# A change to a kernel

A Trainium2 kernel in Tile. Each change is traced through the code before it is run; then its result is given, and at the end why.

## The inputs

From the reference program:

~~~python
D_MODEL = 2048
BATCH = 1
SEQ = 256
DEPTH = 1
DEC_BATCH = 8
DEC_SEQ = 1
PAST_LEN = 2048
PAGE_SIZE = 128
D_MIX = 2 * D_MODEL
D_CONV_GRP = D_MIX // 4
D_SSM = D_MIX - D_CONV_GRP
HEAD_DIM = 64
N_SSM_HEADS = D_SSM // HEAD_DIM
N_SSM_GROUPS = 8
HEADS_PER_GROUP = N_SSM_HEADS // N_SSM_GROUPS
D_STATE = 128
SSM_CONV_W = 4
CONV_MOD_W = 31
CHUNK = 128
D_XBC = D_SSM + 2 * N_SSM_GROUPS * D_STATE
D_IN_PROJ = 2 * D_CONV_GRP + D_SSM + D_XBC + N_SSM_HEADS
D_FF = 5632
PLE_DIM = 256
EPS = 1e-6
kernel_name = "hymba_conformer_ssd_macaron_step"
~~~

The reference program's inputs, by name, type and shape:

~~~text
x_prompt: float32 [1, 256, 2048]
x_sample: float32 [8, 1, 2048]
state_conv_mod: float32 [1, 8, 30, 1024]
state_ssm_conv: float32 [1, 8, 3, 5120]
state_ssm: float32 [1, 8, 48, 64, 128]
p_prompt: float32 [1, 1, 256, 256]
p_sample: float32 [1, 8, 1, 256]
norm_ffn1_pre: float32 [1, 2048]
w_ffn1_gate: float32 [1, 2048, 5632]
w_ffn1_up: float32 [1, 2048, 5632]
w_ffn1_down: float32 [1, 5632, 2048]
norm_ffn1_post: float32 [1, 2048]
norm_mix_pre: float32 [1, 2048]
w_in: float32 [1, 2048, 10288]
conv_mod_w: float32 [1, 31, 1024]
conv_mod_b: float32 [1, 1024]
conv_mod_ln_g: float32 [1, 1024]
conv_mod_ln_b: float32 [1, 1024]
ssm_conv_w: float32 [1, 4, 5120]
ssm_conv_b: float32 [1, 5120]
dt_bias: float32 [1, 48]
a_log: float32 [1, 48]
d_skip: float32 [1, 48]
ssm_norm_g: float32 [1, 3072]
w_out: float32 [1, 4096, 2048]
norm_mix_post: float32 [1, 2048]
norm_ffn2_pre: float32 [1, 2048]
w_ffn2_gate: float32 [1, 2048, 5632]
w_ffn2_up: float32 [1, 2048, 5632]
w_ffn2_down: float32 [1, 5632, 2048]
norm_ffn2_post: float32 [1, 2048]
norm_ple_pre: float32 [1, 2048]
w_ple_gate: float32 [1, 2048, 2048]
w_ple_proj: float32 [1, 256, 2048]
norm_ple_post: float32 [1, 2048]
~~~

## The kernel

This version passes the check below.

~~~python
from collections import deque
from contextlib import ExitStack, nullcontext
import concourse.bass as bass
import concourse.tile as tile
from concourse import mybir
from concourse._compat import with_exitstack
from concourse.masks import make_identity
F32 = mybir.dt.float32
F32R = mybir.dt.float32r
AF = mybir.ActivationFunctionType
ALU = mybir.AluOpType
AX = mybir.AxisListType
LN_EXP = "natural_log_exp_and_others"
TABLES = {
    AF.Silu: "silu_and_others", AF.Sigmoid: "sigmoid_and_others", AF.Exp: LN_EXP, AF.Ln: LN_EXP,
}
P = 128
NP_ = 256
NS = 8
T = NP_ + NS
DM = 2048
KD = DM // P
FF = 5632
KF = FF // P
CM = 8
GRP = 8
HPG = 6
NH = 48
KW = 31
EPS = 1e-6
MT_A, MT_B, MT_Z, MT_X, MT_BM, MT_CM, MT_DT = 0, 8, 16, 40, 64, 72, 80
FF_CHUNKS = [(0, 16), (16, 32), (32, 44)]
GLU_IN = (1, 2, 4, 6)
def _in_order():
    out = [("dt", MT_DT)]
    glu = 0
    def pair():
        nonlocal glu
        out.append(("gb", MT_B + glu))
        out.append(("ga", MT_A + glu))
        glu += 1
    for g in range(GRP):
        out.append(("B", MT_BM + g))
        out.append(("C", MT_CM + g))
        out.append(("x", MT_X + 3 * g))
        if g in GLU_IN:
            pair()
        out.extend(("x", MT_X + 3 * g + j) for j in (1, 2))
        out.extend(("z", MT_Z + 3 * g + j) for j in range(3))
    while glu < CM:
        pair()
    return out
IN_ORDER = _in_order()
def _plan():
    plan = []
    k16 = list(range(KD))
    def ffn(i):
        gu = f"gu{i}"
        for q in range(4):
            plan.append((gu, k16[4 * q : 4 * q + 4], [0, 1, 2, 3]))
        for lo, hi in FF_CHUNKS:
            for f in range(max(lo, 2), hi):
                plan.append((gu, k16, [2 * f]))
                plan.append((gu, k16, [2 * f + 1]))
            for m in range(KD):
                plan.append((f"dn{i}", list(range(lo, hi)), [m]))
    ffn(1)
    for q in range(2):
        plan.append(("pp", [0, 1], list(range(8 * q, 8 * q + 8))))
    first = [m for _, m in IN_ORDER[:4]]
    for q in range(4):
        plan.append(("in", k16[4 * q : 4 * q + 4], first))
    for _, m in IN_ORDER[4:]:
        plan.append(("in", k16, [m]))
    for q in range(6):
        plan.append(("out", list(range(CM + 4 * q, CM + 4 * q + 4)), [0, 1, 2, 3]))
    for m in range(4, KD, 2):
        for q in range(3):
            plan.append(("out", list(range(CM + 8 * q, CM + 8 * q + 8)), [m, m + 1]))
    for m in range(0, KD, 2):
        plan.append(("out", list(range(CM)), [m, m + 1]))
    ffn(2)
    for q in range(4):
        plan.append(("pg", k16[4 * q : 4 * q + 4], [0, 1, 2, 3]))
    for m in range(4, KD):
        plan.append(("pg", k16, [m]))
    return plan
PLAN = _plan()
_COLS = {}
_off = 0
for _n, _w in (
    ("ffn1_pre", KD), ("ffn1_post", KD), ("mix_pre", KD), ("mix_post", KD),
    ("ffn2_pre", KD), ("ffn2_post", KD), ("ple_pre", KD), ("ple_post", KD),
    ("cmw", CM * KW), ("cmb", CM), ("lng", CM), ("lnb", CM),
    ("scw", 160), ("scb", 40), ("dsk", 24), ("sng", 24), ("dtb", 1), ("alog", 1),
):
    _COLS[_n] = (_off, _w)
    _off += _w
NV = _off
class Weights:
    AHEAD = 2
    def __init__(self, tc, pool, w):
        self.tc, self.pool, self.w = tc, pool, w
        self.at = 0
        self.done = []
    def load(self, between=()):
        tc, nc, i = self.tc, self.tc.nc, len(self.done)
        n = len(PLAN[i][1]) * len(PLAN[i][2])
        src = self.w[i, :, : n * P].rearrange("p (n c) -> p n c", n=n)
        tiles = []
        with nullcontext() if between else tc.high_priority():
            for a in range(0, n, 8):
                if a // 8 < len(between):
                    between[a // 8]()
                m = min(8, n - a)
                raw, hi, lo = (
                    self.pool.tile([P, 8, P], t, tag=tag, bufs=bufs, name=f"{tag}{i}_{a}")[:, :m, :]
                    for t, tag, bufs in ((F32, "wraw", 4), (F32R, "whi", 4), (F32R, "wlo", 4))
                )
                self.dma = nc.sync.dma_start(raw, src[:, a : a + m, :])
                nc.scalar.copy(hi, raw)
                nc.vector.tensor_tensor(out=lo, in0=raw, in1=hi.bitcast(F32), op=ALU.subtract)
                tiles += [(hi[:, k, :], lo[:, k, :]) for k in range(m)]
        self.done.append(tiles)
    def next(self):
        want = min(self.at + 1 + self.AHEAD, len(PLAN))
        while len(self.done) < want:
            self.load()
        tiles, self.done[self.at] = self.done[self.at], None
        self.at += 1
        return tiles
@with_exitstack
def kernel_body(ctx: ExitStack, tc: tile.TileContext, a: dict):
    nc = tc.nc
    PS = bass.MemoryType.PSUM
    cpool = ctx.enter_context(tc.tile_pool(name="cpool", bufs=1))
    wpool = ctx.enter_context(tc.tile_pool(name="wpool", bufs=4))
    apool = ctx.enter_context(tc.tile_pool(name="apool", bufs=1))
    acc_ps = ctx.enter_context(tc.tile_pool(name="acc_ps", bufs=5, space=PS))
    ps = ctx.enter_context(tc.tile_pool(name="ps", bufs=3, space=PS))
    dram = ctx.enter_context(tc.tile_pool(name="dram", bufs=1, space=bass.MemoryType.DRAM))
    uid = [0]
    def nm(s):
        uid[0] += 1
        return f"{s}_{uid[0]}"
    def acc_tile():
        return acc_ps.tile([P, T], F32, tag="acc", bufs=5, name=nm("acc"))
    def ps_tile(shape):
        return ps.tile(shape, F32, tag="ps", bufs=3, name=nm("ps"))
    def tmp():
        return apool.tile([P, T], F32, tag="tmp", bufs=6, name=nm("tmp"))
    def act_tile():
        return apool.tile([P, 2, T], F32R, tag="act", bufs=32, name=nm("act"))
    def ytile():
        return apool.tile([P, T], F32, tag="y", bufs=16, name=nm("y"))
    def h_tile():
        return apool.tile([P, 4, T], F32, tag="h", bufs=4, name=nm("h"))
    def rtile():
        return apool.tile([P, T], F32, tag="rr", bufs=3, name=nm("rr"))
    def V(name, i=0):
        o = _COLS[name][0] + i
        return vec[:, o : o + 1]
    def tt(out, in0, in1, op, eng=None):
        return (eng or nc.vector).tensor_tensor(out=out, in0=in0, in1=in1, op=op)
    def stt(out, in0, scalar, in1, op0, op1):
        return nc.vector.scalar_tensor_tensor(
            out=out, in0=in0, scalar=scalar, in1=in1, op0=op0, op1=op1
        )
    order = {"last": None, "set": None}
    def after(ins):
        if order["last"] is not None:
            tc.add_manual_dep(
                ins, order["last"].name,
                mybir.DependencyInfo(mybir.DependencyClass.NoSync, mybir.DependencyReason.DATA),
                reason="table order",
            )
        order["last"] = ins
    def table(name):
        if order["set"] != name:
            order["set"] = name
            after(nc.scalar.preload_act_table_set(name).ins)
    def act(out, in_, func, bias=0.0, scale=1.0):
        if func in TABLES:
            table(TABLES[func])
        i = nc.scalar.activation(out=out, in_=in_, func=func, bias=bias, scale=scale)
        if func in TABLES:
            after(i.ins)
        return i
    def mm3(acc, wt, x, first, last):
        hi, lo = wt
        nc.tensor.matmul(acc, hi, x[:, 0, :], start=first, stop=False)
        nc.tensor.matmul(acc, hi, x[:, 1, :], start=False, stop=False)
        nc.tensor.matmul(acc, lo, x[:, 0, :], start=False, stop=last)
    def split(x, gain=None):
        t = act_tile()
        if gain is None:
            nc.scalar.copy(t[:, 0, :], x)
            tt(t[:, 1, :], x, t[:, 0, :].bitcast(F32), ALU.subtract)
        else:
            act(t[:, 0, :], x, AF.Identity, scale=gain)
            stt(t[:, 1, :], x, gain, t[:, 0, :].bitcast(F32), ALU.mult, ALU.subtract)
        return t
    class SumSq:
        def __init__(self, n, tag="run", pool=None, direct=1, fast=False):
            self.n, self.i, self.tag, self.pool = n, 0, tag, pool or apool
            self.direct, self.fast, self.parts = direct, fast, []
        def add(self, x):
            if self.i == 0:
                self.run = self.pool.tile([P, T], F32, tag=self.tag, bufs=1, name=nm("run"))
                act(self.run, x, AF.Square)
                self.parts.append(self.run)
                self.i = 1
            else:
                s = tmp()
                if self.i == self.n - 1 and self.fast:
                    tt(s, x, x, ALU.mult)
                else:
                    act(s, x, AF.Square)
                self.add_plain(s)
        def add_plain(self, s):
            if self.i == 0:
                self.run = self.pool.tile([P, T], F32, tag=self.tag, bufs=1, name=nm("run"))
                nc.scalar.copy(self.run, s)
                self.parts.append(self.run)
            elif self.i < self.n - self.direct:
                tt(self.run, self.run, s, ALU.add, nc.gpsimd)
            else:
                self.parts.append(s)
            self.i += 1
        def total(self):
            p = ps_tile([P, T])
            for i, s in enumerate(self.parts):
                nc.tensor.matmul(p, ones, s, start=i == 0, stop=i == len(self.parts) - 1)
            return p
    def rsqrt(out, x, bias=0.0, scale=1.0):
        act(out, x, AF.Ln, bias=bias, scale=scale)
        act(out, out, AF.Exp, scale=-0.5)
    def rms_scale(p, n):
        r = rtile()
        rsqrt(r, p, eps1, 1.0 / n)
        return r
    vec = cpool.tile([P, NV], F32, name="vec")
    ident = cpool.tile([P, P], F32, name="ident")
    make_identity(nc, ident)
    ones = cpool.tile([P, P], F32, name="ones")
    nc.gpsimd.memset(ones, 1.0)
    eps1 = cpool.tile([P, 1], F32, name="eps1")
    nc.gpsimd.memset(eps1, EPS)
    ws = Weights(tc, wpool, a["w"])
    h4 = [h_tile() for _ in range(4)]
    def H(k):
        return h4[k // 4][:, k % 4, :]
    bg = deque()
    def gemm_first(xs, kts, nunits):
        accs = [acc_tile() for _ in range(4)]
        n = 0
        total = nunits * 4
        for _ in range(nunits):
            w = ws.next()
            for kk in range(4):
                for m in range(4):
                    mm3(accs[m], w[4 * kk + m], xs[kts[n]], n == 0, n == total - 1)
                n += 1
        return accs
    def gemm_one(xs, kts, nunits=1):
        acc = acc_tile()
        n = 0
        for _ in range(nunits):
            for wt in ws.next():
                mm3(acc, wt, xs[kts[n]], n == 0, n == len(kts) - 1)
                n += 1
        assert n == len(kts)
        return acc
    def ffn(xs, sq, done):
        p = sq.total()
        r = rms_scale(p, DM)
        eq = rtile()
        nc.vector.tensor_scalar(
            out=eq, in0=p, scalar1=EPS / DM, scalar2=EPS * EPS, op0=ALU.mult, op1=ALU.add
        )
        mids = {}
        def mid(f, pg, pu):
            g = tmp()
            tt(g, pg, r, ALU.mult)
            act(g, g, AF.Silu)
            p = tmp()
            tt(p, g, pu, ALU.mult)
            mids[f] = split(p)
        accs = gemm_first(xs, k16, 4)
        mid(0, accs[0], accs[1])
        mid(1, accs[2], accs[3])
        ys = [None] * KD
        for c, (lo, hi) in enumerate(FF_CHUNKS):
            for f in range(max(lo, 2), hi):
                pg = gemm_one(xs, k16)
                pu = gemm_one(xs, k16)
                mid(f, pg, pu)
                if bg and f % 2:
                    bg.popleft()()
            for m in range(KD):
                acc = gemm_one(mids, list(range(lo, hi)))
                if bg and m % 8 == 4:
                    bg.popleft()()
                if c == 0:
                    ys[m] = ytile()
                    nc.scalar.copy(ys[m], acc)
                else:
                    tt(ys[m], ys[m], acc, ALU.add)
                if c == len(FF_CHUNKS) - 1:
                    done(m, ys[m])
            for f in range(lo, hi):
                del mids[f]
        return ys, eq
    def ffn_scale(p, eq):
        t = tmp()
        stt(t, p, 1.0 / DM, eq, ALU.mult, ALU.add)
        rs = rtile()
        rsqrt(rs, t, scale=4.0)
        return rs
    def residual(k, y, rs, gain):
        t = tmp()
        stt(t, y, V(gain, k), rs, ALU.mult, ALU.mult)
        tt(H(k), H(k), t, ALU.add, nc.gpsimd if k % 2 and k > 2 else nc.vector)
    k16 = list(range(KD))
    xs = []
    def load_x(k):
        if not k:
            nc.sync.dma_start(vec[:, :KD], a["vec"][:, :KD])
        nc.sync.dma_start(h4[k // 4][:, k % 4 : k % 4 + 2, :], a["x"][:, k : k + 2, :])
        xs.extend(split(H(i), V("ffn1_pre", i)) for i in (k, k + 1))
    for q in range(4):
        ws.load([lambda k=4 * q + i: load_x(k) for i in (0, 2)])
    nc.sync.dma_start(vec[:, KD:], a["vec"][:, KD:])
    sq = SumSq(KD)
    for k in range(KD):
        sq.add(H(k))
    shist = cpool.tile([P, 40, NS], F32, name="shist")
    vhist = cpool.tile([P, CM, NS], F32, name="vhist")
    ectx = ctx.enter_context(ExitStack())
    ep = ectx.enter_context(tc.tile_pool(name="early", bufs=1))
    def hist_ssm():
        sst = ep.tile([P, 3, 40, NS], F32, name="sst")
        with tc.issue_after(ws.dma.ins):
            nc.sync.dma_start(a["xold"], a["sst"][:, 1:])
            nc.sync.dma_start(sst, a["sst"])
        o = _COLS["scw"][0]
        scw = vec[:, o : o + 160].rearrange("p (c k) -> p c k", k=4)
        for k in range(3):
            tt(sst[:, k], sst[:, k], scw[:, :, k].unsqueeze(2).to_broadcast([P, 40, NS]), ALU.mult, nc.gpsimd)
        tt(shist, sst[:, 0], sst[:, 1], ALU.add, nc.gpsimd)
        tt(shist, shist, sst[:, 2], ALU.add, nc.gpsimd)
    def hist_mod():
        cst = ep.tile([P, KW - 1, CM, NS], F32, name="cst")
        with tc.issue_after(ws.dma.ins):
            nc.sync.dma_start(a["cold"], a["cst"][:, 1:])
            nc.sync.dma_start(cst, a["cst"])
        o = _COLS["cmw"][0]
        cmw = vec[:, o : o + CM * KW].rearrange("p (c k) -> p c k", k=KW)
        for k in range(KW - 1):
            tt(cst[:, k], cst[:, k], cmw[:, :, k].unsqueeze(2).to_broadcast([P, CM, NS]), ALU.mult, nc.gpsimd)
            if k:
                tt(cst[:, 0], cst[:, 0], cst[:, k], ALU.add, nc.gpsimd)
        nc.gpsimd.tensor_copy(vhist, cst[:, 0])
    bg.append(hist_ssm)
    bg.append(hist_mod)
    ysq, hy, yy = (SumSq(KD, f"run{i}", ep) for i in range(3))
    def done1(m, y):
        ysq.add(y)
        if m == 1:
            table(LN_EXP)
        act(y, y, AF.Identity, scale=V("ffn1_post", m))
        t = ep.tile([P, T], F32, tag="hy", bufs=3, name=nm("hy"))
        tt(t, H(m), y, ALU.mult)
        hy.add_plain(t)
        yy.add(y)
    pacts = []
    def load_p():
        pt = act_tile().bitcast(F32)
        nc.sync.dma_start(pt, a["p"])
        pacts.extend(split(pt[:, k, :]) for k in range(2))
    ys, eq = ffn(xs, sq, done1)
    load_p()
    rs = ffn_scale(ysq.total(), eq)
    q2 = tmp()
    tt(q2, yy.total(), rs, ALU.mult)
    stt(q2, hy.total(), 2.0, q2, ALU.mult, ALU.add)
    tt(q2, q2, rs, ALU.mult)
    stt(q2, eq, DM / EPS, q2, ALU.mult, ALU.add)
    r = rtile()
    rsqrt(r, q2, scale=1.0 / DM)
    pproj = dram.tile([P, KD, T], F32, name="pproj")
    for q in range(2):
        w = ws.next()
        for m in range(8):
            acc = acc_tile()
            mm3(acc, w[m], pacts[0], True, False)
            mm3(acc, w[8 + m], pacts[1], False, True)
            if m % 2 == 0:
                t = act_tile().bitcast(F32)
            nc.scalar.copy(t[:, m % 2, :], acc)
            if m % 2:
                nc.sync.dma_start(pproj[:, 8 * q + m - 1 : 8 * q + m + 1, :], t)
    us = []
    for k in range(KD + 2):
        if k < KD:
            t = tmp()
            tt(t, ys[k], rs, ALU.mult, nc.gpsimd if k % 2 and k > 2 else nc.vector)
            tt(H(k), H(k), t, ALU.add, nc.gpsimd if k else nc.vector)
        if k >= 2:
            t = tmp()
            stt(t, H(k - 2), V("mix_pre", k - 2), r, ALU.mult, ALU.mult)
            us.append(split(t))
    ectx.close()
    hsave = dram.tile([P, KD, T], F32, name="hsave")
    for q in range(4):
        nc.sync.dma_start(hsave[:, 4 * q : 4 * q + 4, :], h4[q])
    mctx = ctx.enter_context(ExitStack())
    mp = mctx.enter_context(tc.tile_pool(name="mp", bufs=1))
    tri = mp.tile([P, P], F32, name="tri")
    nc.gpsimd.memset(tri, 1.0)
    nc.gpsimd.affine_select(
        out=tri, in_=tri, pattern=[[1, P]], compare_op=ALU.is_ge, fill=0.0, base=0, channel_multiplier=-1
    )
    tm = mp.tile([P, 2, 2, NH], F32, name="tm")
    acs = mp.tile([P, 2, NH], F32, name="acs")
    dte = mp.tile([P, 2, NH], F32, name="dte")
    cd = mp.tile([P, NH], F32, name="cd")
    dtp = mp.tile([P, 24, NS], F32, name="dtp")
    eap = cpool.tile([P, 24, NS], F32, name="eap")
    xds = cpool.tile([P, 24, NS], F32, name="xds")
    xo = mp.tile([P, 40, 3 + NS], F32, name="xo")
    d_dt = dram.tile([2, NH, NS], F32, name="d_dt")
    d_cs = dram.tile([NH, NP_], F32, name="d_cs")
    d_bc = dram.tile([GRP, 2, NS, P], F32, name="d_bc")
    def do_dt(acc):
        t3 = h_tile()
        xb, e, u = (t3[:NH, i, :] for i in range(3))
        act(xb, acc[:NH], AF.Identity, bias=V("dtb")[:NH])
        act(e, xb, AF.Abs)
        act(e, e, AF.Exp, scale=-1.0)
        nc.vector.tensor_scalar(out=u, in0=e, scalar1=1.0, scalar2=None, op0=ALU.add)
        ln = tmp()[:NH]
        act(ln, u, AF.Ln)
        nc.vector.tensor_scalar(out=u, in0=u, scalar1=-1.0, scalar2=1e-30, op0=ALU.add, op1=ALU.max)
        nc.vector.reciprocal(out=u, in_=u)
        stt(u, ln, 1e-30, u, ALU.max, ALU.mult)
        tt(u, u, e, ALU.mult)
        dt = e
        stt(dt, xb, 0.0, u, ALU.max, ALU.add)
        na = mp.tile([P, 1], F32, name="na")
        act(na[:NH], V("alog")[:NH], AF.Exp)
        dta = u
        nc.vector.tensor_scalar(
            out=dta, in0=dt, scalar1=na[:NH], scalar2=-1.0, op0=ALU.mult, op1=ALU.mult
        )
        nc.sync.dma_start(d_dt[0], dt[:, NP_:])
        nc.sync.dma_start(d_dt[1], dta[:, NP_:])
        for i, dst in ((0, dtp), (1, eap)):
            for q in range(2):
                nc.sync.dma_start(
                    dst[64 * q : 64 * q + 64],
                    d_dt[i].rearrange("(j q) b -> q j b", q=2)[q].partition_broadcast(64),
                )
        act(eap, eap, AF.Exp)
        pt = ps_tile([P, 2, 2, NH])
        for c in range(2):
            for i, s in ((0, dt), (1, dta)):
                nc.tensor.transpose(pt[:, c, i, :], s[:, P * c : P * c + P], ident[:NH, :NH])
        nc.scalar.copy(tm, pt)
        pc = ps_tile([P, 2, 2, NH])
        for c in range(2):
            nc.tensor.matmul(pc[:, 0, c, :], tri, tm[:, c, 1, :], start=True, stop=True)
            nc.tensor.matmul(pc[:, 1, c, :], ones, tm[:, c, 1, :], start=True, stop=True)
        nc.scalar.copy(acs, pc[:, 0])
        tt(dte, pc[:, 1], acs, ALU.subtract)
        act(dte, dte, AF.Exp)
        act(cd, pc[:, 1, 1, :], AF.Exp)
        pf = ps_tile([P, 2, P])
        for c in range(2):
            nc.tensor.matmul(pf[:NH, c, :], tm[:, c, 1, :], tri, start=True, stop=True)
        cs = tmp()[:NH]
        nc.scalar.copy(cs[:, :NP_].rearrange("h (c l) -> h c l", c=2), pf[:NH])
        nc.sync.dma_start(d_cs, cs[:, :NP_])
    def do_conv(acc, i, out):
        nc.scalar.copy(xo[:, i, :], acc[:, NP_ - 3 :])
        act(out, acc, AF.Identity, bias=V("scb", i), scale=V("scw", 4 * i + 3))
        for d in range(1, 4):
            stt(out[:, d:NP_], acc[:, : NP_ - d], V("scw", 4 * i + 3 - d), out[:, d:NP_], ALU.mult, ALU.add)
        tt(out[:, NP_:], out[:, NP_:], shist[:, i, :], ALU.add)
        act(out, out, AF.Silu)
    outk = {}
    def keep(k, x):
        if k < CM + 16:
            outk[k] = split(x)
        else:
            outk[k] = x
    def out_tile(k):
        return tmp() if k < CM + 16 else ytile()
    vout = []
    def do_glu(i, pb, pa):
        if i < len(GLU_IN) + 2:
            v = apool.tile([P, T], F32, tag="v", bufs=2, name=nm("v"))
        else:
            v = yp.tile([P, T], F32, tag="v2", bufs=4, name=nm("v"))
        act(v, pb, AF.Exp, scale=-1.0)
        act(v, v, AF.Ln, bias=1.0)
        act(v, v, AF.Exp, scale=-1.0)
        tt(v, v, pa, ALU.mult)
        nc.sync.dma_start(a["vo"][i], v[:, NP_ - 30 :])
        o = ytile()
        vout.append(o)
        act(o, v, AF.Identity, bias=V("cmb", i), scale=V("cmw", i * KW + KW - 1))
        tt(o[:, NP_:], o[:, NP_:], vhist[:, i, :], ALU.add)
        for d in range(1, KW):
            bg.append(
                lambda d=d: stt(
                    o[:, d:NP_], v[:, : NP_ - d], V("cmw", i * KW + KW - 1 - d), o[:, d:NP_], ALU.mult, ALU.add
                )
            )
    def do_ln():
        sq = SumSq(CM, direct=0)
        for v in vout:
            sq.add_plain(v)
        p = sq.total()
        sq = SumSq(CM, direct=0)
        for v in vout:
            stt(v, p, -1.0 / (CM * P), v, ALU.mult, ALU.add)
            sq.add(v)
        r = rms_scale(sq.total(), CM * P)
        for i, v in enumerate(vout):
            tt(v, v, r, ALU.mult)
            act(v, v, AF.Silu, bias=V("lnb", i), scale=V("lng", i))
            outk[i] = split(v)
    def decays(g):
        hs = slice(HPG * g, HPG * g + HPG)
        ab = []
        for c in range(2):
            t = mp.tile([P, HPG, P], F32, tag="ab", bufs=2, name=nm("ab"))
            nc.sync.dma_start(t, d_cs[hs, P * c : P * c + P].partition_broadcast(P))
            for h in range(HPG):
                i = HPG * g + h
                act(t[:, h, :], t[:, h, :], AF.Relu, bias=acs[:, c, i : i + 1], scale=-1.0)
            act(t, t, AF.Exp, scale=-1.0)
            ab.append(t)
        ea = mp.tile([P, 3, P], F32, tag="ea", bufs=1, name=nm("ea"))
        for q in range(2):
            nc.sync.dma_start(
                ea[64 * q : 64 * q + 64],
                d_cs[hs, P:].rearrange("(j q) l -> q j l", q=2)[q].partition_broadcast(64),
            )
        act(ea, ea, AF.Exp)
        return ab, ea
    def ssd(g, bf, cf, xt, ab, ea):
        hs = slice(HPG * g, HPG * g + HPG)
        y = h_tile()[:, :3, :]
        xdt, btm = [], []
        for c in range(2):
            pt = ps_tile([P, 4, P])
            cols = slice(P * c, P * c + P)
            for j in range(3):
                nc.tensor.transpose(pt[:, j, :], xt[:, j, cols], ident)
            nc.tensor.transpose(pt[:, 3, :], bf[:, cols], ident)
            t = mp.tile([P, HPG, 64], F32, tag="xdt", bufs=2, name=nm("xdt"))
            tt(
                t, pt[:, :3, :].rearrange("p j (q d) -> p (j q) d", q=2),
                tm[:, c, 0, hs].unsqueeze(2).to_broadcast([P, HPG, 64]), ALU.mult,
            )
            xdt.append(t)
            b = mp.tile([P, P], F32, tag="btm", bufs=1, name=nm("btm"))
            nc.scalar.copy(b, pt[:, 3, :])
            btm.append(b)
        pcb = ps_tile([P, 2, P])
        for c in range(2):
            cols = slice(P * c, P * c + P)
            nc.tensor.matmul(pcb[:, c, :], bf[:, cols], cf[:, cols], start=True, stop=True)
        for c in range(2):
            cb = mp.tile([P, P], F32, tag="cb", bufs=1, name=nm("cb"))
            tt(cb, pcb[:, c, :], tri, ALU.mult)
            tt(ab[c], ab[c], cb.unsqueeze(1).to_broadcast([P, HPG, P]), ALU.mult)
        states = []
        for c in range(2):
            t = mp.tile([P, HPG, 64], F32, tag="xde", bufs=1, name=nm("xde"))
            tt(t, xdt[c], dte[:, c, hs].unsqueeze(2).to_broadcast([P, HPG, 64]), ALU.mult)
            pst = ps_tile([P, HPG, 64])
            nc.tensor.matmul(pst, btm[c], t, start=True, stop=True)
            s = mp.tile([P, HPG, 64], F32, tag="st", bufs=2, name=nm("st"))
            if c == 0:
                nc.scalar.copy(s, pst)
            else:
                tt(s, states[0], cd[:, hs].unsqueeze(2).to_broadcast([P, HPG, 64]), ALU.mult, nc.gpsimd)
                tt(s, s, pst, ALU.add)
                nc.sync.dma_start(a["nsp"][g], s.rearrange("p h d -> p (h d)"))
            states.append(s)
        s0 = states[0].rearrange("p h d -> p (h d)")
        for j in range(3):
            pd = ps_tile([P, NP_])
            for c in range(2):
                for q in range(2):
                    nc.tensor.matmul(
                        pd[64 * q : 64 * q + 64, P * c : P * c + P],
                        xdt[c][:, 2 * j + q, :], ab[c][:, 2 * j + q, :], start=True, stop=True,
                    )
            stt(y[:, j, :NP_], xt[:, j, :NP_], V("dsk", 3 * g + j), pd, ALU.mult, ALU.add)
        po = ps_tile([P, 3, P])
        for j in range(3):
            nc.tensor.matmul(po[:, j, :], s0[:, P * j : P * j + P], cf[:, P:NP_], start=True, stop=True)
        tt(ea, ea, po, ALU.mult)
        tt(y[:, :, P:NP_], y[:, :, P:NP_], ea, ALU.add)
        js = slice(3 * g, 3 * g + 3)
        pr = ps_tile([P, 2, P])
        nc.tensor.transpose(pr[:NS, 0, :], bf[:, NP_:], ident)
        nc.tensor.transpose(pr[:NS, 1, :], cf[:, NP_:], ident)
        rows = mp.tile([P, 2, P], F32, tag="rows", bufs=1, name=nm("rows"))
        nc.scalar.copy(rows[:NS], pr[:NS])
        nc.sync.dma_start(d_bc[g].rearrange("i b n -> b i n"), rows[:NS])
        cbc = mp.tile([P, NS, P], F32, tag="cbc", bufs=1, name=nm("cbc"))
        nc.sync.dma_start(cbc, d_bc[g, 1].partition_broadcast(P))
        ych = mp.tile([P, 3, NS], F32, tag="ych", bufs=1, name=nm("ych"))
        for j in range(3):
            h0 = mp.tile([P, NS, P], F32, tag="h0", bufs=2, name=nm("h0"))
            nc.sync.dma_start(h0, a["hst"][3 * g + j])
            tt(h0, h0, cbc, ALU.mult, nc.gpsimd)
            nc.vector.tensor_reduce(out=ych[:, j, :], in_=h0, op=ALU.add, axis=AX.X)
        prod = mp.tile([P, NS], F32, tag="prod", bufs=1, name=nm("prod"))
        tt(prod, bf[:, NP_:], cf[:, NP_:], ALU.mult)
        pcs = ps_tile([P, NS])
        nc.tensor.matmul(pcs, ones, prod, start=True, stop=True)
        tt(xds[:, js, :], xt[:, :, NP_:], dtp[:, js, :], ALU.mult)
        tt(ych, ych, eap[:, js, :], ALU.mult)
        sy = mp.tile([P, 3, NS], F32, tag="sy", bufs=1, name=nm("sy"))
        tt(sy, xds[:, js, :], pcs.unsqueeze(1).to_broadcast([P, 3, NS]), ALU.mult)
        tt(ych, ych, sy, ALU.add)
        o = _COLS["dsk"][0] + 3 * g
        tt(sy, xt[:, :, NP_:], vec[:, o : o + 3].unsqueeze(2).to_broadcast([P, 3, NS]), ALU.mult)
        tt(y[:, :, NP_:], ych, sy, ALU.add)
        return y
    def gate(g, y, zs):
        tt(y, y, zs, ALU.mult)
        sq = SumSq(3, direct=0)
        for j in range(3):
            sq.add(y[:, j, :])
        t = tmp()
        rsqrt(t, sq.total(), eps1, 1.0 / 384)
        for j in range(3):
            k = CM + 3 * g + j
            o = out_tile(k)
            stt(o, y[:, j, :], V("sng", 3 * g + j), t, ALU.mult, ALU.mult)
            keep(k, o)
    def finish_gate():
        if pend:
            gate(*pend.pop())
    first = gemm_first(us, k16, 4)
    pend = []
    nglu = 0
    for n, (kind, m) in enumerate(IN_ORDER):
        acc = first[n] if n < 4 else gemm_one(us, k16)
        if kind == "dt":
            do_dt(acc)
        elif kind == "B":
            bct = mp.tile([P, 2, T], F32, tag="bc", bufs=2, name=nm("bc"))
            do_conv(acc, m - MT_X, bct[:, 0, :])
        elif kind == "C":
            do_conv(acc, m - MT_X, bct[:, 1, :])
        elif kind == "x":
            g, j = divmod(m - MT_X, 3)
            if j == 0:
                xt = h_tile()[:, :3, :]
            do_conv(acc, m - MT_X, xt[:, j, :])
            if j == 0:
                finish_gate()
                ab, ea = decays(g)
            if j == 2:
                y = ssd(g, bct[:, 0, :], bct[:, 1, :], xt, ab, ea)
        elif kind == "z":
            g, j = divmod(m - MT_Z, 3)
            if j == 0:
                zs = h_tile()[:, :3, :]
            act(zs[:, j, :], acc, AF.Silu)
            if j == 2:
                pend.append((g, y, zs))
        elif kind == "gb":
            pb = acc
        elif kind == "ga":
            do_glu(nglu, pb, acc)
            nglu += 1
            if nglu == len(GLU_IN) + 1:
                finish_gate()
                nc.sync.dma_start(a["xo"], xo)
                mctx.close()
                yctx = ctx.enter_context(ExitStack())
                yp = yctx.enter_context(tc.tile_pool(name="yp", bufs=1))
            if nglu == CM:
                bg.append(do_ln)
        for _ in range(4):
            if bg:
                bg.popleft()()
    for k in range(CM + 16, CM + 24):
        outk[k] = split(outk[k])
    ys = [None] * KD
    def out1(m, acc):
        ys[m] = ytile() if m < 8 else yp.tile([P, T], F32, tag="y2", bufs=8, name=nm("y2"))
        nc.scalar.copy(ys[m], acc)
        for _ in range(10):
            if bg:
                bg.popleft()()
    def gemm_pair(kts):
        accs = [acc_tile() for _ in range(2)]
        for u in range(0, len(kts), 8):
            w = ws.next()
            for m in range(2):
                for i in range(8):
                    mm3(accs[m], w[2 * i + m], outk[kts[u + i]], u + i == 0, u + i == len(kts) - 1)
        return accs
    accs = gemm_first(outk, list(range(CM, CM + 24)), 6)
    for m in range(4):
        out1(m, accs[m])
    for m in range(4, KD, 2):
        accs = gemm_pair(list(range(CM, CM + 24)))
        out1(m, accs[0])
        out1(m + 1, accs[1])
    while bg:
        bg.popleft()()
    ysq = SumSq(KD)
    for m in range(0, KD, 2):
        accs = gemm_pair(list(range(CM)))
        if m < 8:
            h4[m // 2] = h_tile()
            with tc.issue_after(ws.dma.ins):
                nc.sync.dma_start(h4[m // 2], hsave[:, 2 * m : 2 * m + 4, :])
        for i in range(2):
            tt(ys[m + i], ys[m + i], accs[i], ALU.add)
            ysq.add(ys[m + i])
        if m == 0:
            table(LN_EXP)
    rs = rms_scale(ysq.total(), DM)
    xs = []
    sq = SumSq(KD)
    for k in range(KD):
        residual(k, ys[k], rs, "mix_post")
        xs.append(split(H(k), V("ffn2_pre", k)))
        sq.add(H(k))
    yctx.close()
    uctx = ctx.enter_context(ExitStack())
    up = uctx.enter_context(tc.tile_pool(name="up", bufs=2))
    def update(j, bb):
        s = up.tile([P, NS, P], F32, tag="s", bufs=3, name=nm("s"))
        with tc.issue_after(ws.dma.ins):
            nc.sync.dma_start(s, a["hst"][j])
        tt(s, s, eap[:, j, :].unsqueeze(2).to_broadcast([P, NS, P]), ALU.mult, nc.gpsimd)
        for b in range(NS):
            stt(s[:, b, :], bb[:, b, :], xds[:, j, b : b + 1], s[:, b, :], ALU.mult, ALU.add)
        nc.sync.dma_start(a["nss"][j], s)
    bbs = {}
    def update_all(j):
        if j % 3 == 0:
            bbs[0] = up.tile([P, NS, P], F32, tag="bb", bufs=2, name=nm("bb"))
            with tc.issue_after(ws.dma.ins):
                nc.sync.dma_start(bbs[0], d_bc[j // 3, 0].partition_broadcast(P))
        update(j, bbs[0])
    for j in range(24):
        bg.append(lambda j=j: update_all(j))
    ysq = SumSq(KD)
    def done2(m, y):
        ysq.add(y)
        if m == 1:
            table(LN_EXP)
    ys, eq = ffn(xs, sq, done2)
    assert not bg
    uctx.close()
    rs = ffn_scale(ysq.total(), eq)
    sq = SumSq(KD)
    xs = []
    for k in range(KD):
        residual(k, ys[k], rs, "ffn2_post")
        xs.append(split(H(k), V("ple_pre", k)))
        sq.add(H(k))
    r = rms_scale(sq.total(), DM)
    esq = SumSq(KD, fast=True)
    accs = gemm_first(xs, k16, 4)
    gp = ctx.enter_context(tc.tile_pool(name="gp", bufs=1))
    e4 = []
    for m in range(KD):
        if m % 4 == 0:
            e4.append(gp.tile([P, 4, T], F32, tag="e4", bufs=4, name=nm("e4")))
            with tc.issue_after(ws.dma.ins):
                nc.sync.dma_start(e4[-1], pproj[:, m : m + 4, :])
        e = e4[-1][:, m % 4, :]
        acc = accs[m] if m < 4 else gemm_one(xs, k16)
        t = tmp()
        tt(t, acc, r, ALU.mult)
        act(t, t, AF.Sigmoid)
        tt(e, e, t, ALU.mult)
        esq.add(e)
        act(e, e, AF.Identity, scale=V("ple_post", m))
    rs = rms_scale(esq.total(), DM)
    for eng, share in ((nc.vector, TAIL_VECTOR), (nc.gpsimd, TAIL_GENERAL)):
        waiting = []
        for k, n in share + [(None, 0)] * 2:
            if n:
                e, h = (t[k // 4][:, k % 4 : k % 4 + n, :] for t in (e4, h4))
                tc.keep_in_program_order(tt(e, e, rs.unsqueeze(1).to_broadcast([P, n, T]), ALU.mult, eng))
                waiting.append((k, n, e, h))
            if waiting and (len(waiting) == 2 or not n):
                k, n, e, h = waiting.pop(0)
                tc.keep_in_program_order(tt(h, h, e, ALU.add, eng))
                nc.sync.dma_start(a["y"][:, k : k + n, :], h)
TAIL_VECTOR = [(0, 2), (2, 2), (4, 2), (6, 2), (8, 2), (10, 1)]
TAIL_GENERAL = [(14, 2), (12, 2), (11, 1)]
_OUTS = [
    ("y", (P, KD, T)),
    ("vo", (CM, P, KW - 1 + NS)),
    ("cold", (P, KW - 2, CM, NS)),
    ("xo", (P, 40, 3 + NS)),
    ("xold", (P, 2, 40, NS)),
    ("nsp", (GRP, P, HPG * 64)),
    ("nss", (24, P, NS, P)),
]
def _tiles(m):
    k, n = m.shape
    return m.reshape(k // P, P, n // P, P)
def _feat(v):
    return v.reshape(v.shape[0] // P, P, *v.shape[1:]).swapaxes(0, 1)
def layout(inp):
    import numpy as np
    f32 = np.float32
    g = {k: np.asarray(v)[0] for k, v in inp.items() if k not in ("x_prompt", "x_sample")}
    mats = {}
    for i in (1, 2):
        gu = np.stack([_tiles(g[f"w_ffn{i}_gate"]), _tiles(g[f"w_ffn{i}_up"])], axis=3)
        mats[f"gu{i}"] = gu.reshape(KD, P, 2 * KF, P)
        mats[f"dn{i}"] = _tiles(g[f"w_ffn{i}_down"])
    win = np.zeros((DM, 81 * P), f32)
    win[:, : 80 * P + NH] = g["w_in"]
    mats["in"] = _tiles(win)
    mats["out"] = _tiles(g["w_out"])
    mats["pp"] = _tiles(g["w_ple_proj"])
    mats["pg"] = _tiles(g["w_ple_gate"])
    w = np.zeros((len(PLAN), P, 16 * P), f32)
    for i, (name, kts, mts) in enumerate(PLAN):
        u = mats[name][kts][:, :, mts].transpose(1, 0, 2, 3)
        w[i, :, : u.shape[1] * u.shape[2] * P] = u.reshape(P, -1)
    xs = np.concatenate([np.asarray(inp["x_prompt"])[0], np.asarray(inp["x_sample"])[:, 0]], axis=0)
    ps = np.concatenate([g["p_prompt"][0], g["p_sample"][:, 0]], axis=0)
    vec = np.zeros((P, NV), f32)
    def put(name, v):
        o, n = _COLS[name]
        vec[: v.shape[0], o : o + n] = v.reshape(v.shape[0], n)
    for n in ("ffn1_pre", "ffn1_post", "mix_pre", "mix_post", "ffn2_pre", "ffn2_post", "ple_pre", "ple_post"):
        put(n, _feat(g[f"norm_{n}"]))
    put("cmw", _feat(g["conv_mod_w"].T))
    put("cmb", _feat(g["conv_mod_b"]))
    put("lng", _feat(g["conv_mod_ln_g"]))
    put("lnb", _feat(g["conv_mod_ln_b"]))
    put("scw", _feat(g["ssm_conv_w"].T))
    put("scb", _feat(g["ssm_conv_b"]))
    put("dsk", _feat(np.repeat(g["d_skip"], 64)))
    put("sng", _feat(g["ssm_norm_g"]))
    put("dtb", g["dt_bias"][:, None])
    put("alog", g["a_log"][:, None])
    st = g["state_ssm"]
    arrays = {
        "w": w,
        "x": _feat(xs.T),
        "p": _feat(ps.T),
        "vec": vec,
        "cst": g["state_conv_mod"].reshape(NS, KW - 1, CM, P).transpose(3, 1, 2, 0),
        "sst": g["state_ssm_conv"].reshape(NS, 3, 40, P).transpose(3, 1, 2, 0),
        "hst": st.reshape(NS, 24, P, P).transpose(1, 2, 0, 3),
    }
    return {k: np.ascontiguousarray(v) for k, v in arrays.items()}
def build(arrays):
    import concourse.bacc as bacc
    nc = bacc.Bacc("TRN2", target_bir_lowering=False, num_devices=1)
    aps = {}
    for name, v in arrays.items():
        aps[name] = nc.dram_tensor(f"in_{name}", v.shape, mybir.dt.from_np(v.dtype), kind="ExternalInput").ap()
    for name, shape in _OUTS:
        aps[name] = nc.dram_tensor(f"out_{name}", shape, F32, kind="ExternalOutput").ap()
    with tile.TileContext(nc, schedule_with_timeline_sim=True) as tc:
        kernel_body(tc, aps)
    return nc
def collect(o):
    import numpy as np
    y = o["y"].transpose(2, 1, 0).reshape(T, DM)
    vo = o["vo"].transpose(2, 0, 1).reshape(KW - 1 + NS, CM * P)
    cold = o["cold"].transpose(3, 1, 2, 0).reshape(NS, KW - 2, CM * P)
    xo = o["xo"].transpose(2, 1, 0).reshape(3 + NS, 40 * P)
    xold = o["xold"].transpose(3, 1, 2, 0).reshape(NS, 2, 40 * P)
    nsp = o["nsp"].reshape(GRP, P, HPG, 64).transpose(0, 2, 3, 1).reshape(NH, 64, P)
    nss = o["nss"].transpose(2, 0, 1, 3).reshape(NS, NH, 64, P)
    c = np.ascontiguousarray
    return (
        c(y[None, :NP_]),
        c(y[NP_:, None]),
        c(vo[None, None, : KW - 1]),
        c(xo[None, None, :3]),
        c(nsp[None, None]),
        c(np.concatenate([cold, vo[KW - 1 :, None]], axis=1)[None]),
        c(np.concatenate([xold, xo[3:, None]], axis=1)[None]),
        c(nss[None]),
    )
def kernel(**inputs):
    from concourse.bass_utils import run_bass_kernel_spmd
    arrays = layout(inputs)
    nc = build(arrays)
    r = run_bass_kernel_spmd(nc, [{f"in_{k}": v for k, v in arrays.items()}], core_ids=[0])
    return collect({n: r.results[0][f"out_{n}"] for n, _ in _OUTS})
~~~

## The check

Each version is built for the chip and then run in the instruction-level simulator with its race detector on. The run must end, and the outputs must be finite and agree with the reference within bounds. A version can fail by a data race, a semaphore race, a deadlock, NaN or inf, wrong values, a read of memory that it has not written, or a refusal by the build. The simulator fills memory that was never written with NaN and refuses most reads of bytes that still belong to an earlier tile. Tile gives a tile its slot at its first write; tiles of one tag take their slots in the order in which the code first writes them, while other ready work may be reordered; a deadlock over slots is found when the kernel is built.

## Change 1, to the kernel above

~~~diff
--- before.py
+++ after.py
@@ -30,6 +30,7 @@
 EPS = 1e-6
 MT_A, MT_B, MT_Z, MT_X, MT_BM, MT_CM, MT_DT = 0, 8, 16, 40, 64, 72, 80
 FF_CHUNKS = [(0, 16), (16, 32), (32, 44)]
+FIRST_FF, FIRST_IN, FIRST_PG = 6, 8, 6
 GLU_IN = (1, 2, 4, 6)
 def _in_order():
     out = [("dt", MT_DT)]
@@ -56,10 +57,10 @@
     k16 = list(range(KD))
     def ffn(i):
         gu = f"gu{i}"
-        for q in range(4):
-            plan.append((gu, k16[4 * q : 4 * q + 4], [0, 1, 2, 3]))
+        for q in range(8):
+            plan.append((gu, k16[2 * q : 2 * q + 2], list(range(FIRST_FF))))
         for lo, hi in FF_CHUNKS:
-            for f in range(max(lo, 2), hi):
+            for f in range(max(lo, FIRST_FF // 2), hi):
                 plan.append((gu, k16, [2 * f]))
                 plan.append((gu, k16, [2 * f + 1]))
             for m in range(KD):
@@ -67,10 +68,10 @@
     ffn(1)
     for q in range(2):
         plan.append(("pp", [0, 1], list(range(8 * q, 8 * q + 8))))
-    first = [m for _, m in IN_ORDER[:4]]
-    for q in range(4):
-        plan.append(("in", k16[4 * q : 4 * q + 4], first))
-    for _, m in IN_ORDER[4:]:
+    first = [m for _, m in IN_ORDER[:FIRST_IN]]
+    for q in range(8):
+        plan.append(("in", k16[2 * q : 2 * q + 2], first))
+    for _, m in IN_ORDER[FIRST_IN:]:
         plan.append(("in", k16, [m]))
     for q in range(6):
         plan.append(("out", list(range(CM + 4 * q, CM + 4 * q + 4)), [0, 1, 2, 3]))
@@ -80,9 +81,9 @@
     for m in range(0, KD, 2):
         plan.append(("out", list(range(CM)), [m, m + 1]))
     ffn(2)
-    for q in range(4):
-        plan.append(("pg", k16[4 * q : 4 * q + 4], [0, 1, 2, 3]))
-    for m in range(4, KD):
+    for q in range(8):
+        plan.append(("pg", k16[2 * q : 2 * q + 2], list(range(FIRST_PG))))
+    for m in range(FIRST_PG, KD):
         plan.append(("pg", k16, [m]))
     return plan
 PLAN = _plan()
@@ -251,15 +252,15 @@
     def H(k):
         return h4[k // 4][:, k % 4, :]
     bg = deque()
-    def gemm_first(xs, kts, nunits):
-        accs = [acc_tile() for _ in range(4)]
+    def gemm_first(xs, kts, nunits, nm=4):
+        accs = [acc_tile() if m < 5 else ps_tile([P, T]) for m in range(nm)]
         n = 0
-        total = nunits * 4
+        per = len(kts) // nunits
         for _ in range(nunits):
             w = ws.next()
-            for kk in range(4):
-                for m in range(4):
-                    mm3(accs[m], w[4 * kk + m], xs[kts[n]], n == 0, n == total - 1)
+            for kk in range(per):
+                for m in range(nm):
+                    mm3(accs[m], w[nm * kk + m], xs[kts[n]], n == 0, n == len(kts) - 1)
                 n += 1
         return accs
     def gemm_one(xs, kts, nunits=1):
@@ -286,12 +287,12 @@
             p = tmp()
             tt(p, g, pu, ALU.mult)
             mids[f] = split(p)
-        accs = gemm_first(xs, k16, 4)
-        mid(0, accs[0], accs[1])
-        mid(1, accs[2], accs[3])
+        accs = gemm_first(xs, k16, 8, FIRST_FF)
+        for f in range(FIRST_FF // 2):
+            mid(f, accs[2 * f], accs[2 * f + 1])
         ys = [None] * KD
         for c, (lo, hi) in enumerate(FF_CHUNKS):
-            for f in range(max(lo, 2), hi):
+            for f in range(max(lo, FIRST_FF // 2), hi):
                 pg = gemm_one(xs, k16)
                 pu = gemm_one(xs, k16)
                 mid(f, pg, pu)
@@ -328,8 +329,8 @@
             nc.sync.dma_start(vec[:, :KD], a["vec"][:, :KD])
         nc.sync.dma_start(h4[k // 4][:, k % 4 : k % 4 + 2, :], a["x"][:, k : k + 2, :])
         xs.extend(split(H(i), V("ffn1_pre", i)) for i in (k, k + 1))
-    for q in range(4):
-        ws.load([lambda k=4 * q + i: load_x(k) for i in (0, 2)])
+    for q in range(8):
+        ws.load([lambda k=2 * q: load_x(k)])
     nc.sync.dma_start(vec[:, KD:], a["vec"][:, KD:])
     sq = SumSq(KD)
     for k in range(KD):
@@ -649,11 +650,11 @@
     def finish_gate():
         if pend:
             gate(*pend.pop())
-    first = gemm_first(us, k16, 4)
+    first = gemm_first(us, k16, 8, FIRST_IN)
     pend = []
     nglu = 0
     for n, (kind, m) in enumerate(IN_ORDER):
-        acc = first[n] if n < 4 else gemm_one(us, k16)
+        acc = first[n] if n < FIRST_IN else gemm_one(us, k16)
         if kind == "dt":
             do_dt(acc)
         elif kind == "B":
@@ -776,7 +777,7 @@
         sq.add(H(k))
     r = rms_scale(sq.total(), DM)
     esq = SumSq(KD, fast=True)
-    accs = gemm_first(xs, k16, 4)
+    accs = gemm_first(xs, k16, 8, FIRST_PG)
     gp = ctx.enter_context(tc.tile_pool(name="gp", bufs=1))
     e4 = []
     for m in range(KD):
@@ -785,7 +786,7 @@
             with tc.issue_after(ws.dma.ins):
                 nc.sync.dma_start(e4[-1], pproj[:, m : m + 4, :])
         e = e4[-1][:, m % 4, :]
-        acc = accs[m] if m < 4 else gemm_one(xs, k16)
+        acc = accs[m] if m < FIRST_PG else gemm_one(xs, k16)
         t = tmp()
         tt(t, acc, r, ALU.mult)
         act(t, t, AF.Sigmoid)
~~~

### Trace

1. The diff, hunk by hunk.
- Constants: `FIRST_FF, FIRST_IN, FIRST_PG = 6, 8, 6`.
- `_plan.ffn`: the first gate/up block becomes 8 units of 2 k-tiles × 6 columns; the single-column loop starts at f = 3.
- `_plan` "in": 8 units of 2 × 8 tiles for `IN_ORDER[:8]`; the rest stay single.
- `_plan` "pg": 8 units of 2 × 6; singles from m = 6.
- `gemm_first`: new argument `nm`; accumulators 0..4 from tag "acc" (bufs 5), 5 and up from tag "ps" (bufs 3); weight index `w[nm * kk + m]`.
- `ffn`: three `mid` calls on `accs[0..5]`.
- Preload: 8 `ws.load` calls before any `ws.next`, one `load_x` each.
- Mixer: `first` holds 8 accumulators, used for n < 8.
- Tail: 6 accumulators, used for m < 6.

2. Indices and shapes. `layout` builds `u = mats[name][kts][:, :, mts].transpose(1, 0, 2, 3)`, so tile kk·len(mts) + m, which matches `w[nm * kk + m]`. Unit sizes are 12, 16 and 12 tiles, within `16 * P` columns. `per = 16 // 8 = 2`, so n runs 0..15; start at n = 0, stop at n = 15. The "out" call `gemm_first(outk, list(range(CM, CM + 24)), 6)` gives per = 24 // 6 = 4 and nm = 4, and the stop at n = 23 equals the old `total - 1`. A 12-tile unit loads as groups of 8 and 4 through `m = min(8, n - a)`.

3. Does the argument `nm` break the naming helper? `acc_tile` and `ps_tile` are defined in `kernel_body` and resolve `nm` there, not in `gemm_first`; the shadow is local. `ps_tile([P, T])` is 264 × 4 = 1056 bytes per partition, inside one 2 KiB bank, in PSUM, a legal matmul output. Banks stay 5 + 3 = 8.

4. Preload: do 8 loads with 4 slots each of "wraw", "whi", "wlo" block? Each load has groups a = 0 and a = 8; `between` has length 1, so `load_x(2q)` is written just before unit q's first DMA. ScalarE order: splits of x0, x1, the `hi` copies of unit 0, splits of x2, x3, unit 1, and so on. The `hi` tiles of unit 2 need the slots of unit 0, released by unit 0's matmuls. Those need xs[0], xs[1] and six accumulators, all available earlier. The `sq.add(H(k))` squares follow and need only the x DMAs; `sq.total()` needs them and takes one "ps" tile `p`.

5. That `p` against `accs[5]`. In the code `p = sq.total()` comes before `gemm_first`, and both have tag "ps", so `p` is first written before `accs[5]`. `p` needs all 16 H(k), hence all `load_x` DMAs on the sync queue, and the ScalarE squares. `accs[5]` is first written in unit 0 at n = 0, and unit 0's whi slot is released only after that write. The weight DMAs need "wraw" slots: units 0 and 1 fill 4 raw and 4 hi/lo slots; raw frees after hi and lo are made, so units 2 and 3 can fill raw again, and unit 4's DMA then waits. The x DMAs and the squares do not depend on data from the weights, and Tile may reorder ready work other than first writes of one tag. The h4 tiles and the "act" tiles of `split` (16 of 32 slots) need no weight slot. So `p` can be finished ahead of unit 0 if the scheduler moves the x loads past the blocked weight loads. This place is a doubtful one, not a proven cycle.

6. The `mid` calls in `ffn`. "ps" then holds `p` (until `rms_scale` and `eq` read it) and `accs[5]`: two of three slots. `mid(2, accs[4], accs[5])` reads it and frees it; `mid` itself takes no PSUM. The following `gemm_one` calls need "acc" slots, freed by `mid(0, ...)` and `mid(1, ...)`. The chain ends without a cycle, in both calls of `ffn`.

7. The mixer. `_in_order` gives: n = 0 dt, 1 B0, 2 C0, 3 x0, then, since 0 is not in `GLU_IN`, 4 x1, 5 x2, 6 z0, 7 z1. `accs = [acc_tile() if m < 5 else ps_tile([P, T]) ...]` puts x2, z0, z1 in tag "ps". All three are first written at kk = 0 of unit 0 and fill all 3 slots until their readers finish.

8. Who asks for "ps" next? At n = 0 `do_dt` runs `pt = ps_tile([P, 2, 2, NH])`, then `pc`, then `pf`. They are written after the three accumulators in code order, so each waits for a release. Can the readers of first[5..7] run ahead of `do_dt`?
- first[5] is read by `do_conv(acc, m - MT_X, xt[:, 2, :])`, first[6] and first[7] by `act(zs[:, j, :], acc, AF.Silu)`.
- Data alone would allow it only with slots: `xt` and `zs` are tag "h" (bufs 4), with `t3` before them; h4 slots free after the `hsave` DMAs. Those slots exist.
- But `act` chains every function in `TABLES`: `after(i.ins)` adds a manual edge to `order["last"]`. Silu, Exp and Ln are all in the chain.

9. The chain in code order inside `do_dt`: `act(e, e, AF.Exp)`, `act(ln, u, AF.Ln)`, `act(na, ..., AF.Exp)`, `act(eap, eap, AF.Exp)`, then `act(dte, dte, AF.Exp)` and `act(cd, pc[:, 1, 1, :], AF.Exp)`. The last two need `pc`, which needs `tm`, which is `nc.scalar.copy(tm, pt)`. Every later Silu is ordered behind them: the z0 and z1 Silus cannot issue before `pt` and `pc` have slots. So first[6] and first[7] are held until `pc` is written.

10. Can first[5] free a slot on its own? In `do_conv` the readers of `acc` are `nc.scalar.copy(xo[:, i, :], ...)`, the Identity `act` and three `stt`; the Silu reads only `out`. Identity and copy are not chained. `xt` is first written by x0's Identity, after `t3`. So first[5] can be released by reordering, giving one free slot. Then `pt` takes it and is released by the copy to `tm`; `pc` takes it and is released after the `acs` copy, the `dte` subtract and the `cd` Exp; `pf` takes it. Step 8's suspicion closes for `do_dt` if the scheduler hoists that work.

11. Continuing with one slot. After `cd`: Silus of B, C, x0, then `decays(0)` Exps (need `d_cs` from `pf`), Silus of x1, x2. `ssd(0)` has no chained activation, so the z0 Silu follows x2's in the chain. It needs `zs`, first written after `y` of tag "h" in code order. `y` is first written by the `stt` reading `pd`. "ps" order in `ssd`: `pt`(c=0), `pt`(c=1), `pcb`, `pst`, `pst`, `pd`. With first[6], first[7] held until `zs` exists, all of these pass through one slot.

12. One slot in `ssd`. `pt`(c=1) is released only after `nc.scalar.copy(b, pt[:, 3, :])` into "btm" with `bufs=1`. That slot holds btm[0], released by `nc.tensor.matmul(pst, btm[0], t)`. That `pst` needs a "ps" slot and comes after `pt`(c=1) and `pcb` in tag order. The only free slot is held by `pt`(c=1). The cycle: `pt`(1) waits on btm[0], which waits on `pst`(0), which waits on a slot held by `pt`(1), first[6], first[7]; the last two wait on `zs`, behind `y`, behind `pd`, behind `pst`. The old code had three slots here and needed two.

13. Tail. `rms_scale(sq.total(), DM)` takes one "ps" slot, `accs[5]` another, freed at m = 5 by `tt(t, acc, r, ALU.mult)`; `esq.total()` comes later. No shortage.

14. Weighing. Indices and shapes agree. Step 5 is a possible stall. Steps 10 to 12 give a slot cycle that holds even under the most favourable reordering, and it rests on printed lines: three of three "ps" slots taken, "btm" with one buffer, tag order of "h" and "ps". The forecast is a deadlock found when the kernel is built.

Verdict before the run: it deadlocks (chance of passing: 4 in 100).

### Result

The version deadlocked.

~~~text
DeadlockException: Deadlock detected!
Tile h0_500_10027 (needed by I-10028, InstDMACopy from kernel.py::622) is waiting for a slot of tag 'h0' of pool 'mp' (bufs=2); all of that tag's slots are held by h0_498_10019, h0_499_10023.
Tile ab_522_10343 (needed by I-10344, InstDMACopy from kernel.py::540) is waiting for a slot of tag 'ab' of pool 'mp' (bufs=2); all of that tag's slots are held by ab_471_9906, ab_472_9916.
Tile ea_524_10361 (needed by I-10362, InstDMACopy from kernel.py::548) is waiting for a slot of tag 'ea' of pool 'mp' (bufs=1); all of that tag's slots are held by ea_473_9925.
Tile acc_530_10573 (needed by I-10586, InstMatmult from kernel.py::192) is waiting for a slot of tag 'acc' of pool 'acc_ps' (bufs=5); all of that tag's slots are held by acc_505_10045, acc_509_10244, acc_525_10365, acc_526_10426, acc_529_10500.
Tile ps_481_9963 (needed by I-9964, InstMatmult from kernel.py::576) is waiting for a slot of tag 'ps' of pool 'ps' (bufs=3); all of that tag's slots are held by ps_461_9357, ps_462_9358, ps_478_9954.
Tile whi157_0_10575 (needed by I-10578, InstTensorCopy from kernel.py::122) is waiting for a slot of tag 'whi' of pool 'wpool' (bufs=4); all of that tag's slots are held by whi155_0_10428, whi155_8_10434, whi156_0_10502, whi156_8_10508.
Tile btm_480_9961 (needed by I-9962, InstTensorCopy from kernel.py::571) is waiting for a slot of tag 'btm' of pool 'mp' (bufs=1); all of that tag's slots are held by btm_477_9952.
Tile xde_487_9978 (needed by I-9979, InstTensorTensor from kernel.py::165) is waiting for a slot of tag 'xde' of pool 'mp' (bufs=1); all of that tag's slots are held by xde_484_9972.
Tile wraw159_0_10811 (needed by I-10814, InstDMACopy from kernel.py::121) is waiting for a slot of tag 'wraw' of pool 'wpool' (bufs=4); all of that tag's slots are held by wraw157_0_10574, wraw157_8_10580, wraw158_0_10744, wraw158_8_10750.
[cut]
~~~

## Trying a fix

Step 12 found it: ps_461 and ps_462 are the z0 and z1 accumulators, ps_478 is pt(1), ps_481 is pcb; btm_480 waits on btm_477. A repair must keep z out of "ps" during ssd(0); six columns end at x2, which ssd needs anyway.

~~~diff
--- before.py
+++ after.py
@@ -31,5 +31,5 @@
 MT_A, MT_B, MT_Z, MT_X, MT_BM, MT_CM, MT_DT = 0, 8, 16, 40, 64, 72, 80
 FF_CHUNKS = [(0, 16), (16, 32), (32, 44)]
-FIRST_FF, FIRST_IN, FIRST_PG = 6, 8, 6
+FIRST_FF, FIRST_IN, FIRST_PG = 6, 6, 6
 GLU_IN = (1, 2, 4, 6)
 def _in_order():
~~~

Only x2 remains in "ps" during do_dt, leaving two slots for pt, pc and pf, and do_conv frees it before ssd(0), which then has all three as before the change. PLAN, gemm_first and the mixer loop all read FIRST_IN, so 2 × 6 tiles per unit agree. The remaining risk is a fault in ffn(2) or the tail that the deadlock hid; there p and accs[5] take two of three slots, so it weighs little. Chance of passing: 88 in 100.

The patched version passed the check.

The run confirms that the "ps" deadlock is gone and that no second fault shows in the check; it was not run on a chip. The patch cures the fault. It gives up z0 and z1 in the mixer's first block, and keeps the blocks of six. "A repair must keep z out" is too strong: step 12 counts a need of two slots, so one z accumulator could stay, though no run tested that.

## Why change 1 failed

The rule comes from Tile's slot order and the code: tag "ps" has `bufs=3`, its tiles are first written in code order, and `ssd` needs two of its slots at once because "btm" has `bufs=1`. Before the change every first-block accumulator was in tag "acc", so all three "ps" slots stayed free for `ssd`. The wait is circular.

On a chip. The build stops while the instructions are being ordered, so no program exists and nothing reaches a chip.

The trace in hindsight. Step 12 decided it: the message shows its three "ps" holders and the "btm" wait. The "ps" waiter named is `pcb`, which step 12 placed ahead of `pst`.

Step 4's "six accumulators, all available earlier" is false: five are, while `accs[5]` is first written after `p` of tag "ps". Step 5 corrected this. Step 8's "Those slots exist" does not hold for `zs`: it left out `y`, which comes between `xt` and `zs` in tag "h" and is first written from `pd`; step 11 supplied it.

Steps 5 and 10 rested on a guess about scheduler reordering. Step 10 is confirmed: ps_460, the x2 accumulator, is not among the holders and ps_478 has a slot, so `do_dt` got through. Step 5's stall did not occur: the patched version keeps the same preload, with `accs[5]` still in "ps" after `p`, and it passed.

To carry over. When a change borrows slots of a scratch PSUM tag for long-lived accumulators, find where each borrowed tile is last read and count the slots left for every user of that tag up to that point, including users that must hold two at once through a `bufs=1` tile.
